# Adaptive-norm SSD and windowed-attention block with a product-key expert layer

A Trainium2 kernel in Tile, and a series of changes to it. Each change is traced through the code, then its result is given.

The first phase modulates the input into `hhi`/`hlo` and projects it with three-matmul split products. It runs the SSD branch and the windowed attention, while generators such as `rest` stream the `w_ada` rows between matmul groups. The second phase applies the output projection, `norm1` and the first query columns; the third makes the remaining queries, takes top-16 choices and runs the `dense_u` loop, which also pumps `choose`, `build` and the row fetches for block 0. The last phase multiplies by `vT`, normalizes and stores. PSUM tiles come from the ring `ps` with one buffer per named slot, SBUF tiles from tagged pools, and each slot passes to its next tile only after the last access of the previous one.

## The inputs

The reference program's inputs, by name, type and shape:

~~~text
x: float32 [1, 512, 2048]
c: float32 [1, 2048]
w_ada: float32 [1, 2048, 12288]
b_ada: float32 [1, 12288]
w_in: float32 [1, 2048, 3856]
conv_w: float32 [1, 4, 1536]
conv_b: float32 [1, 1536]
dt_bias: float32 [1, 16]
a_log: float32 [1, 16]
d_skip: float32 [1, 16]
ssm_norm_g: float32 [1, 1024]
attn_sinks: float32 [1, 16]
attn_norm_g: float32 [1, 1024]
w_out: float32 [1, 2048, 2048]
ln1_g: float32 [1, 2048]
ln1_b: float32 [1, 2048]
peer_w_q: float32 [1, 2048, 2048]
peer_sub_keys: float32 [1, 8, 2, 128, 128]
peer_u: float32 [1, 16384, 2048]
peer_v: float32 [1, 16384, 2048]
ln2_g: float32 [1, 2048]
ln2_b: float32 [1, 2048]
~~~

## The kernel

This version passes the check below. Parts that the changes do not touch are left out, as marked.

~~~python
import math
from contextlib import ExitStack, nullcontext
import numpy as np
import concourse.bass as bass
import concourse.tile as tile
from concourse import mybir
from concourse.masks import make_identity
F32 = mybir.dt.float32
F32R = mybir.dt.float32r
F16 = mybir.dt.float16
I32 = mybir.dt.int32
U32 = mybir.dt.uint32
AF = mybir.ActivationFunctionType
ALU = mybir.AluOpType
AX = mybir.AxisListType
PSUM = bass.MemoryType.PSUM
P = 128
S = 512
D = 2048
NK = D // P
NB = S // P
H = 16
ALPHA = 2.0 ** 0.25
EPS = 1e-5
NEG = -1.0e30
LOW = -3.0e38
WAVE = ((0, 4), (4, 4), (8, 4), (12, 4))
SHARE = (4, 4, 8, 8)
RATE_X = 2
RATE_Z = 2.5
RATE_S = 0.6
EARLY_Q = 4
GATE2 = 5
TAIL = ((0, 1, 2, 3), (0, 2), (0,))
G_SCALE = 32768.0
GB = 1
T0 = GB * P
ND = NB - GB
NT = S - T0
U0 = 9
U1 = 112
C_C = 0
C_BADA = 16
C_CW = C_BADA + 64
C_CB = C_CW + 48
C_D = C_CB + 12
C_GS = C_D + 8
C_GA = C_GS + 8
C_L1G = C_GA + 8
C_L1B = C_L1G + 16
NCOL = C_L1B + 16
def make_plan():
    plan = [[] for _ in range(P)]
    def spread(kind, b, steps, t0, t1):
        done = 0
        for i in range(t0, t1):
            want = -(-steps * (i + 1 - t0) // (t1 - t0))
            plan[i].append((kind, b, want - done))
            done = want
    spread("c", 0, 18, 0, U0 - 1)
# ... lines 61 to 69 left out
class Tags:
    def __init__(self, pool, default=2, **bufs):
        self.pool, self.default, self.bufs, self.alias = pool, default, bufs, {}
    def tile(self, shape, dt, name, tag):
        tag = self.alias.get(tag, tag)
        return self.pool.tile(shape, dt, name=name, tag=tag, bufs=self.bufs.get(tag, self.default))
class Ring:
    def __init__(self):
        self.slots, self.turn = {}, {}
    def add(self, pool, tag, *names):
        self.slots.setdefault(tag, []).extend((pool, n) for n in names)
    def tile(self, shape, dt, name, tag):
        n = self.turn.get(tag, 0)
        self.turn[tag] = n + 1
        pool, slot = self.slots[tag][n % len(self.slots[tag])]
        return pool.tile(shape, dt, name=name, tag=slot, bufs=1)
def body(ctx, tc, I, out, dbg=None):
    nc = tc.nc
    V, A, G, T = nc.vector, nc.scalar, nc.gpsimd, nc.tensor
    def dump(name, ap):
        if dbg is not None and name in dbg:
            nc.sync.dma_start(dbg[name], ap)
    ps = Ring()
    psp = ctx.enter_context(tc.tile_pool(name="psp", bufs=1, space=PSUM))
# ... lines 94 to 98 left out
    const = ctx.enter_context(tc.tile_pool(name="const", bufs=1))
    hp = ctx.enter_context(tc.tile_pool(name="hp", bufs=1))
    stp = ctx.enter_context(tc.tile_pool(name="stp", bufs=1))
# ... lines 102 to 106 left out
    cols = const.tile([P, NCOL], F32, name="cols")
    nc.sync.dma_start(cols, I["cols"])
    smallr = const.tile([P, 48], F32, name="smallr")
    nc.scalar.dma_start(smallr, I["small"].to_broadcast([P, 48]))
    ident = const.tile([P, P], F32, name="ident")
    make_identity(nc, ident)
    ones = const.tile([P, P], F32, name="ones")
    G.memset(ones, 1.0)
    triu = const.tile([P, P], F32, name="triu")
    G.affine_select(triu, ones, pattern=[[1, P]], compare_op=ALU.is_ge, fill=0.0, base=0, channel_multiplier=-1)
    iota = const.tile([P, P], F32, name="iota")
    G.iota(iota, pattern=[[1, P]], base=0, channel_multiplier=0, allow_small_or_imprecise_dtypes=True)
    iota16 = const.tile([P, P], F16, name="iota16")
    V.tensor_copy(iota16, iota)
    shift1 = const.tile([P, 16], F32, name="shift1")
    scale1 = const.tile([P, 16], F32, name="scale1")
    shift2 = const.tile([P, 16], F32, name="shift2")
    scale2 = const.tile([P, 16], F32, name="scale2")
    cs = const.tile([P, 16], F32, name="cs")
# ... lines 126 to 131 left out
    ct_ = const.tile([P, 16], F32, name="ct_")
    ch = const.tile([P, 16], F32, name="ch")
# ... lines 134 to 136 left out
    def split(st, raw, shape, tag, gain=None):
        hi = st.tile(shape, F32R, name="hi", tag=tag + "hi")
        lo = st.tile(shape, F32R, name="lo", tag=tag + "lo")
        return hi, lo, split_into(hi, lo, raw, gain)
    def split_into(hi, lo, raw, gain=None):
        if gain is None:
            A.copy(hi, raw)
            return V.tensor_tensor(lo, raw, hi.bitcast(F32), ALU.subtract)
        else:
            A.activation(hi, raw, AF.Copy, scale=gain)
            return V.scalar_tensor_tensor(lo, raw, gain, hi.bitcast(F32), ALU.mult, ALU.subtract)
    def mm3(ps, lh, ll, rh, rl, start, stop):
        T.matmul(ps, lh, rh, start=start, stop=False)
        T.matmul(ps, lh, rl, start=False, stop=False)
        return T.matmul(ps, ll, rh, start=False, stop=stop)
    def rsq(pool, v, n, scale, tag):
        b = pool.tile([P, n], F32, name="rb", tag=tag + "b")
        t = pool.tile([P, n], F32, name="rt", tag=tag + "t")
        w = pool.tile([P, n], F32, name="rw", tag=tag + "w")
        V.tensor_scalar(b, v, scale, EPS, ALU.mult, ALU.add)
        A.sqrt(w, b)
        V.reciprocal(t, w)
        V.tensor_tensor(w, t, t, ALU.mult)
        V.tensor_tensor(w, w, b, ALU.mult)
        V.tensor_scalar(w, w, -0.5, 1.5, ALU.mult, ALU.add)
        V.tensor_tensor(t, t, w, ALU.mult)
        return t
    def ada(st, ps, ac, m, slot, dst, plus=None, pieces=((0, 1024), (1024, 1024))):
        for c0, w in pieces:
            n = 1024 // w
            acc = ac.tile([P, w], F32, name="acc", tag="ada")
            for k0 in range(0, 16, n):
                raw = st.tile([P, n, w], F32, name="wa", tag="raw" if (w == 512 and k0 // n % 2) else "rawa")
                nc.sync.dma_start(raw, I["w_ada"][k0 * P:(k0 + n) * P, m * D + c0:m * D + c0 + w].rearrange(
                    "(k p) c -> p k c", p=P))
                for kt in range(k0, k0 + n):
                    with tc.issue_after(pace[0]):
                        if kt == 0:
                            V.tensor_scalar(acc, raw[:, 0, :], cs[:, 0:1], None, ALU.mult)
                        else:
                            V.scalar_tensor_tensor(acc, raw[:, kt - k0, :], cs[:, kt:kt + 1], acc, ALU.mult, ALU.add)
                yield
            if plus is not None:
                pc = ps.tile([P, 512], F32, name="pc", tag="pc")
                for j in range(w // P):
                    T.matmul(pc[:, j:j + 1], acc[:, j * P:(j + 1) * P], ones[:, 0:1], start=True, stop=True)
                d0, dn = c0 // P, w // P
                V.scalar_tensor_tensor(dst[:, d0:d0 + dn], pc[:, :dn], plus,
                                       cols[:, C_BADA + slot * 16 + d0:C_BADA + slot * 16 + d0 + dn], ALU.add, ALU.add)
                continue
            for j in range(w // 512):
                osl = slice(c0 + j * 512, c0 + (j + 1) * 512)
                row = ac.tile([1, 512], F32, name="grow", tag="pre")
                nc.scalar.dma_start(row, I["bg"][slot:slot + 1, osl])
                pc = ps.tile([P, 512], F32, name="pc", tag="pc")
                T.matmul(pc[0:1, :], ones[:, 0:1], acc[:, j * 512:(j + 1) * 512], start=True, stop=True)
                V.tensor_tensor(row, pc[0:1, :], row, ALU.add)
                nc.scalar.dma_start(dst[:, osl], row)
    def run(gen):
        for _ in gen:
            pass
    pace = [None]
    def pump(gen, n):
        for _ in range(n):
            if next(gen, gen) is gen:
                return
    with ExitStack() as sa:
        mx = sa.enter_context(tc.tile_pool(name="mx", bufs=1))
        rt = Tags(sa.enter_context(tc.tile_pool(name="rt", bufs=2)), bT=1, cT=1, xdt=1, btok=1, cbm=1, hst=1, sc=1, sq=1, ada=1)
        win = I["w_in"]
        hhi = hp.tile([P, NK, S], F32R, name="hhi", tag="ahi")
        hlo = hp.tile([P, NK, S], F32R, name="hlo", tag="alo")
        turn = [0]
        def early(m, slot, dst, plus, d0, n):
            w, c0, step = n * P, d0 * P, 16 // n
            mv = SHARE[d0 // 4]
            acc = rt.tile([P, w], F32, name="acc", tag="ada")
            pc = ps.tile([P, 512], F32, name="pc", tag="pc")
            for k0 in range(0, NK, step):
                pool, tag = ((rt, "xdt"), (rt, "sc"), (mx, "ya0"), (mx, "ya1"))[turn[0] % 4]
                turn[0] += 1
                raw = pool.tile([P, step, w], F32, name="wa", tag=tag)
                nc.sync.dma_start(raw, I["w_ada"][k0 * P:(k0 + step) * P, m * D + c0:m * D + c0 + w].rearrange(
                    "(k p) c -> p k c", p=P))
                for k in range(step):
# ... lines 222 to 226 left out
                    else:
                        V.scalar_tensor_tensor(acc, raw[:, k, :], cs[:, kk:kk + 1], acc, ALU.mult, ALU.add)
                yield
            row = rt.tile([1, w], F32, name="erow", tag="pre")
            A.copy(row, pc[0:1, :w])
            for j in range(n):
                T.matmul(pc[:, j:j + 1], acc[:, j * P:(j + 1) * P], ones[:, 0:1], start=True, stop=False)
                T.matmul(pc[:, j:j + 1], row[:, j * P:(j + 1) * P], ones[0:1, 0:1], start=False, stop=True)
            V.scalar_tensor_tensor(dst[:, d0:d0 + n], pc[:, :n], plus,
                                   cols[:, C_BADA + slot * 16 + d0:C_BADA + slot * 16 + d0 + n], ALU.add, ALU.add)
        def ada1(d0, n):
            yield from early(1, 1, scale1, 1.0, d0, n)
            yield from early(0, 0, shift1, 0.0, d0, n)
        def modulate(d0, n):
            for k in range(d0, d0 + n):
                xr = rt.tile([P, S], F32, name="xr", tag="t0")
                nc.scalar.dma_start(xr, I["xT"][:, k, :])
                A.activation(xr, xr, AF.Identity, scale=scale1[:, k:k + 1], bias=shift1[:, k:k + 1])
                split_into(hhi[:, k, :], hlo[:, k, :], xr)
        def partgemm(src, ps_tile, k0, n, tag="raw"):
            raw = st.tile([P, n, P], F32, name="wi", tag=tag)
            nc.sync.dma_start(raw, src[:, k0:k0 + n, :])
            hi, lo, ins = split(st, raw, [P, n, P], "w")
            pace[0] = ins.ins
            for k in range(n):
                kk = k0 + k
                mm3(ps_tile, hi[:, k, :], lo[:, k, :], hhi[:, kk, :], hlo[:, kk, :], kk == 0, kk == NK - 1)
        def colgemm(src, ps_tile, rate):
            for half in range(2):
                partgemm(src, ps_tile, half * 8, 8)
                due[0] += rate
                pump(rest, int(due[0]))
                due[0] -= int(due[0])
        def modrest():
            yield from ada(st, ps, rt, 2, 0, g1s)
            yield from ada(st, ps, rt, 4, 3, scale2, 1.0)
            yield from ada(st, ps, rt, 3, 2, shift2, 0.0, ((0, 1024),))
        rest = modrest()
        due = [0.0]
        yssd = mx.tile([P, 8, S], F32, name="yssd")
        hcw = mx.tile([P, 60], F32, name="hcw")
        V.tensor_scalar(hcw, cols[:, C_CW:C_CW + 60], 0.5, None, ALU.mult)
        def conv_silu(ci, pst, dst):
            pre = rt.tile([P, S + 3], F32, name="pre", tag="pre")
            G.memset(pre[:, 0:3], 0.0)
            A.copy(pre[:, 3:], pst)
            u = rt.tile([P, S], F32, name="cu", tag="t0")
            A.activation(u, pst, AF.Identity, scale=hcw[:, ci * 4 + 3:ci * 4 + 4], bias=hcw[:, 48 + ci:49 + ci])
            for w in range(3):
                V.scalar_tensor_tensor(u, pre[:, w:w + S], hcw[:, ci * 4 + w:ci * 4 + w + 1], u, ALU.mult, ALU.add)
            th = rt.tile([P, S], F32, name="th", tag="t1")
            A.activation(th, u, AF.Tanh)
            V.scalar_tensor_tensor(dst, th, 1.0, u, ALU.add, ALU.mult)
        gt_ = {}
        def group_tiles(g):
            gt_["bT"] = rt.tile([P, S], F32, name="bT", tag="bT")
            gt_["cT"] = rt.tile([P, S], F32, name="cT", tag="cT")
            return [gt_["bT"], gt_["cT"]] + [yssd[:, g * 4 + j, :] for j in range(4)]
        dsts = group_tiles(0)
        kT = mx.tile([P, P + S], F32, name="kT")
        G.memset(kT[:, :P], 0.0)
        pieces = WAVE
        run(ada1(*pieces[0]))
        modulate(*pieces[0])
        wave = [ps.tile([P, 512], F32, name=f"pw{i}", tag=("acc", "acc", "s", "s", "po", "m", "m")[i]) for i in range(7)]
        for q, (d0, n) in enumerate(pieces):
            end = q + 1 == len(pieces)
            ahead = iter(()) if end else ada1(*pieces[q + 1])
            for i in range(7):
                partgemm(win[i if i < 6 else 12], wave[i], d0, n, ("raw", "rawa")[i % 2])
                pump(ahead, 1)
                if end and i < 6:
                    conv_silu(i, wave[i], dsts[i])
                elif end:
                    A.copy(kT[:, P:], wave[i])
            if not end:
                run(ahead)
                modulate(*pieces[q + 1])
        vtok = mx.tile([P, NB, P], F32, name="vtok")
        dt = mx.tile([P, NB, H], F32, name="dt")
        pv = [ps.tile([P, 512], F32, name=f"pv{b}", tag="ssmm"[b]) for b in range(NB)]
        for qd in range(4):
            raw = st.tile([P, 4, 256], F32, name="wv", tag="raw")
# ... lines 310 to 319 left out
        sp = [mx.tile([P, NB, H], F32, name=f"sp{i}") for i in range(4)]
# ... lines 321 to 334 left out
        an = mx.tile([P, H], F32, name="an")
        A.activation(an, smallr[:, H:2 * H], AF.Exp)
        da = mx.tile([P, NB, H], F32, name="da")
        V.scalar_tensor_tensor(da, dt, -1.0, an[:, None, :].to_broadcast([P, NB, H]), ALU.mult, ALU.mult)
        acol = mx.tile([P, NB, H], F32, name="acol")
        dte = mx.tile([P, NB, H], F32, name="dte")
        cd = mx.tile([P, NB, H], F32, name="cd")
        daf = da.rearrange("p c h -> p (c h)")
        pc = ps.tile([P, 512], F32, name="pc", tag="m")
# ... lines 344 to 350 left out
        pr = ps.tile([P, 512], F32, name="pr", tag="m")
        for b in range(NB):
            T.matmul(pr[:H, b * P:(b + 1) * P], da[:, b, :], triu, start=True, stop=True)
        asplit = mx.tile([P, S], F32R, name="asplit")
        pick = mx.tile([P, H], F32R, name="pick")
# ... lines 356 to 360 left out
        def ssd_tokens(i):
            g = ssd["g"]
            src = ssd["bT"] if i == 0 else yssd[:, g * 4 + i - 2, :]
            pt = ps.tile([P, 512], F32, name="pt", tag="m")
            for b in range(NB):
                T.transpose(pt[:, b * P:(b + 1) * P], src[:, b * P:(b + 1) * P], ident)
            if i == 0:
                btok, cbm = ssd["btok"], ssd["cbm"]
                V.tensor_copy(btok.rearrange("p c n -> p (c n)"), pt)
                pcb = ps.tile([P, 512], F32, name="pcb", tag="m")
# ... lines 371 to 381 left out
        def ssd_begin(g, bT, cT):
            ssd.update(g=g, bT=bT, cT=cT)
            ssd["xdt"] = rt.tile([P, NB, S], F32, name="xdt", tag="xdt")
            ssd["btok"] = rt.tile([P, NB, P], F32, name="btok", tag="btok")
            ssd["cbm"] = rt.tile([P, NB, P], F32, name="cbm", tag="cbm")
            ssd["hst"] = rt.tile([P, 3, S], F32, name="hst", tag="hst")
        def ssd_states():
            g, xdt, hst = ssd["g"], ssd["xdt"], ssd["hst"]
            for b in range(NB - 1):
                xd = rt.tile([P, S], F32, name="xd", tag="t0")
                V.tensor_tensor(xd.rearrange("p (r q) -> p r q", q=64), xdt[:, b, :].rearrange("p (r q) -> p r q", q=64),
                                dte[:, b, g * 8:g * 8 + 8].unsqueeze(2).to_broadcast([P, 8, 64]), ALU.mult)
                pst = ps.tile([P, 512], F32, name="pst", tag="m")
# ... lines 395 to 397 left out
                else:
                    hm = rt.tile([P, S], F32, name="hm", tag="t1")
# ... lines 400 to 403 left out
        def ssd_heads(j):
            g, xdt, hst, cbm, cT = ssd["g"], ssd["xdt"], ssd["hst"], ssd["cbm"], ssd["cT"]
            py = ps.tile([P, 512], F32, name="py", tag="po")
            for r in range(2):
                h = g * 8 + j * 2 + r
                pa = ps.tile([P, 512], F32, name="par", tag="s")
                T.matmul(pa, pick[:48, h:h + 1].to_broadcast([48, P]), asplit[:48, :], start=True, stop=True)
                e = rt.tile([P, S], F32, name="e", tag="e")
# ... lines 412 to 415 left out
                ct = rt.tile([P, 3 * P], F32, name="ct", tag="ct")
# ... lines 417 to 420 left out
                for b in range(NB):
                    sl = slice(b * P, (b + 1) * P)
                    T.matmul(py[r * 64:(r + 1) * 64, sl], xdt[:, b, hs], e[:, sl], start=True, stop=b == 0)
                    if b > 0:
                        T.matmul(py[r * 64:(r + 1) * 64, sl], hst[:, b - 1, hs], ct[:, (b - 1) * P:b * P], start=False, stop=True)
            yv = yssd[:, g * 4 + j, :]
            V.scalar_tensor_tensor(yv, yv, cols[:, C_D + g * 4 + j:C_D + g * 4 + j + 1], py, ALU.mult, ALU.add)
# ... lines 428 to 431 left out
        for n, i in enumerate((2, 3, 4, 5, 0, 1)):
            if n == 4:
                dsts = group_tiles(1)
            pa = ps.tile([P, 512], F32, name="pa", tag="acc")
            colgemm(win[6 + i], pa, RATE_X)
            conv_silu(6 + i, pa, dsts[i] if i < 2 else yssd[:, 2 + i, :])
            if n < 4:
                ssd_heads(n)
        ya = [mx.tile([P, 4, S], F32, name=f"ya{i}", tag=f"ya{i}") for i in range(2)]
        yatt = [ya[i // 4][:, i % 4, :] for i in range(8)]
        mask = mx.tile([P, 2, 256], F32, name="mask")
# ... lines 443 to 447 left out
        rsum = mx.tile([P, 8], F32, name="rsum")
        G.memset(rsum, 0.0)
        def square_sum(c, y):
            sq = rt.tile([P, S], F32, name="sq", tag="sq")
            A.activation(sq, y, AF.Square)
            pc = ps.tile([P, 512], F32, name="pq", tag="m")
            for b in range(NB):
                T.matmul(pc[:, b:b + 1], sq[:, b * P:(b + 1) * P], ones[:, 0:1], start=True, stop=True)
            V.tensor_tensor(rsum[:, c:c + NB], rsum[:, c:c + NB], pc[:, 0:NB], ALU.add)
        probs = {}
        def scores(i):
            pa = ps.tile([P, 512], F32, name="pa", tag="acc")
            colgemm(win[13 + i], pa, RATE_Z)
            q = rt.tile([P, S], F32, name="q", tag="t1")
            A.copy(q, pa)
            sc = rt.tile([P, NB, 2, 256], F32, name="sc", tag="xdt" if i % 2 else "sc")
            for b0 in (0, 2):
                pS = [ps.tile([P, 512], F32, name=f"pS{r}", tag="s") for r in range(2)]
                for b in (b0, b0 + 1):
                    for r in range(2):
                        rs = slice(r * 64, (r + 1) * 64)
                        T.matmul(pS[r][:, (b - b0) * 256:(b - b0 + 1) * 256], q[rs, b * P:(b + 1) * P],
                                 kT[rs, b * P:b * P + 256], start=True, stop=True)
                mk = mask if b0 == 0 else mask[:, 1:2, :].to_broadcast([P, 2, 256])
                for r in range(2):
                    V.scalar_tensor_tensor(sc[:, b0:b0 + 2, r, :], pS[r].rearrange("p (b k) -> p b k", b=2), 0.125,
                                           mk, ALU.mult, ALU.add)
            mm = rt.tile([P, NB, 2], F32, name="mm", tag="mm")
# ... lines 476 to 478 left out
            es = rt.tile([P, NB, 2], F32, name="es", tag="es")
# ... lines 480 to 482 left out
            sm = rt.tile([P, NB, 2], F32, name="sm", tag="sm")
# ... lines 484 to 490 left out
        def values(i):
            sc, sm = probs.pop(i)
            po = ps.tile([P, 512], F32, name="po", tag="po")
            for b in range(NB):
                pp = ps.tile([P, 512], F32, name="pp", tag="m")
                for r in range(2):
                    V.tensor_scalar(sc[:, b, r, :], sc[:, b, r, :], sm[:, b, r:r + 1], None, ALU.mult)
                    for kb in range(2):
                        if b == 0 and kb == 0:
                            continue
                        T.transpose(pp[:, (r * 2 + kb) * P:(r * 2 + kb + 1) * P], sc[:, b, r, kb * P:(kb + 1) * P], ident)
                pT = rt.tile([P, 4, P], F32, name="pT", tag="e")
                if b == 0:
                    A.copy(pT[:, 1, :], pp[:, P:2 * P])
                    A.copy(pT[:, 3, :], pp[:, 3 * P:4 * P])
                else:
                    A.copy(pT.rearrange("p a l -> p (a l)"), pp)
                for r in range(2):
                    od = po[r * 64:(r + 1) * 64, b * P:(b + 1) * P]
                    vs = slice(r * 64, (r + 1) * 64)
                    if b > 0:
                        T.matmul(od, vtok[:, b - 1, vs], pT[:, r * 2, :], start=True, stop=False)
                    T.matmul(od, vtok[:, b, vs], pT[:, r * 2 + 1, :], start=b == 0, stop=True)
            V.tensor_copy(yatt[i], po)
            square_sum(4, yatt[i])
        def gate(i):
            pa = ps.tile([P, 512], F32, name="pa", tag="acc")
            colgemm(win[21 + i], pa, RATE_Z)
            zh = rt.tile([P, S], F32, name="zh", tag="t0")
            th = rt.tile([P, S], F32, name="zt", tag="t1")
            A.activation(zh, pa, AF.Copy, scale=0.5)
            A.activation(th, pa, AF.Tanh, scale=0.5)
            V.scalar_tensor_tensor(th, th, 1.0, zh, ALU.add, ALU.mult)
            V.tensor_tensor(yssd[:, i, :], yssd[:, i, :], th, ALU.mult)
            square_sum(0, yssd[:, i, :])
# ... lines 526 to 535 left out
        for i in range(1, 8):
            scores(i)
            values(i - 1)
            if i != 4:
                gate(i if i < 4 else i - 1)
        values(7)
        gate(7)
        run(rest)
        rms = const.tile([P, 8], F32, name="rms")
        V.tensor_copy(rms, rsq(rt, rsum, 8, 1.0 / 1024, "q"))
# ... lines 546 to 550 left out
    keep = ctx.enter_context(tc.tile_pool(name="keep", bufs=1))
    h2t = keep.tile([P, D], F32, name="h2t")
    gacc = keep.tile([P, D], F32, name="gacc")
    exi = keep.tile([P, P], I32, name="exi")
    adot = keep.tile([P, P], F32, name="adot")
    gw0 = keep.tile([P, P], F32, name="gw0")
    ps.slots["acc"] = [(psp, f"b{n}") for n in range(6)]
    ps.slots["m"] = ps.slots["pc"] = [(psp, "b6"), (psp, "b7")]
    h2hi, h2lo = hhi, hlo
    def colgemm2(src, ps_tile, c0, c1=S):
        for half in range(2):
            raw = st.tile([P, 8, P], F32, name="wu", tag="raw")
            nc.sync.dma_start(raw, src[:, half * 8:half * 8 + 8, :])
            hi, lo, ins = split(st, raw, [P, 8, P], "w")
            pace[0] = ins.ins
            for k in range(8):
                kk = half * 8 + k
                mm3(ps_tile, hi[:, k, :], lo[:, k, :], h2hi[:, kk, c0:c1], h2lo[:, kk, c0:c1], kk == 0, kk == NK - 1)
        return hi, lo, ins
    with ExitStack() as sb:
        xb = sb.enter_context(tc.tile_pool(name="xb", bufs=1))
        rt = Tags(sb.enter_context(tc.tile_pool(name="rtB", bufs=2)), t1=5, ada=1)
        g1 = xb.tile([P, D], F32, name="g1")
        xres = xb.tile([P, NB, D], F32, name="xres")
        stats = xb.tile([P, NB, 4, 6], F32, name="stats")
        mv = xb.tile([P, NB, 2], F32, name="mv")
        st.slots["rawa"] = [(xb, "ra0"), (xb, "ra1")]
        gc = xb.tile([P, 16], F32, name="gc")
        bc = xb.tile([P, 16], F32, name="bc")
        shifting = ada(st, ps, rt, 3, 2, shift2, 0.0, ((1024, 1024),))
        def queries(hc):
            pa = ps.tile([P, 512], F32, name="pq", tag="acc")
            colgemm2(I["w_q"][hc], pa[:, :2 * P], 0, 2 * P)
            A.copy(gacc[:, hc * S:hc * S + 2 * P], pa[:, :2 * P])
        def norm1(b):
            V.bn_aggr(mv[:, b, :], stats[:, b, :, :])
            rs = rsq(rt, mv[:, b, 1:2], 1, 1.0, "l")
            sl = slice(b * P, (b + 1) * P)
            for q in range(4):
                xq = xres[:, b, q * 512:(q + 1) * 512]
                V.tensor_scalar(xq, xq, mv[:, b, 0:1], rs[:, 0:1], ALU.subtract, ALU.mult)
                pt = ps.tile([P, 512], F32, name="pt", tag="m")
                for k in range(4):
                    T.transpose(pt[:, k * P:(k + 1) * P], xres[:, b, (q * 4 + k) * P:(q * 4 + k + 1) * P], ident)
                hT = rt.tile([P, 4, P], F32, name="hT", tag="hT")
                for k in range(4):
                    kk = q * 4 + k
                    if k < 3:
                        A.activation(hT[:, k, :], pt[:, k * P:(k + 1) * P], AF.Identity,
                                     scale=gc[:, kk:kk + 1], bias=bc[:, kk:kk + 1])
                    else:
                        V.tensor_scalar(hT[:, k, :], pt[:, k * P:(k + 1) * P], gc[:, kk:kk + 1], bc[:, kk:kk + 1],
                                        ALU.mult, ALU.add)
                hi, lo = h2hi[:, q * 4:q * 4 + 4, sl], h2lo[:, q * 4:q * 4 + 4, sl]
                A.copy(hi, hT)
                G.tensor_tensor(lo, hT, hi.bitcast(F32), ALU.subtract)
                if b < GB:
                    pb = ps.tile([P, 512], F32, name="pb", tag="m")
                    for k in range(4):
                        T.transpose(pb[:, k * P:(k + 1) * P], hT[:, k, :], ident)
                    A.copy(h2t[:, q * 512:(q + 1) * 512], pb)
            nc.scalar.dma_start(xns[b], xres[:, b, :])
        for tbs, dc in [(t, d) for t in ((0, 1), (2, 3)) for d in range(4)]:
            dsl = slice(dc * 512, (dc + 1) * 512)
            t1 = {}
            for half in (1, 0):
                pa = {b: ps.tile([P, 512], F32, name=f"po{b}", tag="acc") for b in tbs}
                for q in range(4):
                    raw = st.tile([P, 2, 512], F32, name="wo", tag="raw")
                    nc.sync.dma_start(raw, I["w_out"][dc, half * 2 + q // 2][:, q % 2 * 2:q % 2 * 2 + 2, :])
                    hi, lo, ins = split(st, raw, [P, 2, 512], "w")
                    pace[0] = ins.ins
                    for b in tbs:
                        sl = slice(b * P, (b + 1) * P)
                        for k in range(2):
                            kk = (1 - half) * 8 + q * 2 + k
                            mm3(pa[b], hhi[:, kk, sl], hlo[:, kk, sl], hi[:, k, :], lo[:, k, :],
                                q == 0 and k == 0, q == 3 and k == 1)
                    if dc or tbs[0]:
                        due[0] += RATE_S
                        pump(shifting, int(due[0]))
                        due[0] -= int(due[0])
                if tbs[0] and dc == 3 and half == 0:
                    for hc in range(EARLY_Q):
                        queries(hc)
                if half == 1:
                    if tbs[0] == 0:
                        nc.scalar.dma_start(g1[:, dsl], g1s[0:1, dsl].to_broadcast([P, 512]))
                    for b in tbs:
                        nc.scalar.dma_start(xres[:, b, dsl], I["x"][b * P:(b + 1) * P, dsl])
                for b in tbs:
                    if half == 1:
                        t1[b] = rt.tile([P, 512], F32, name="t1", tag="t1")
# ... lines 644 to 651 left out
            if tbs[0] and dc == 0:
                run(shifting)
                V.tensor_tensor(gc, cols[:, C_L1G:C_L1G + 16], scale2, ALU.mult)
                V.tensor_tensor(bc, cols[:, C_L1B:C_L1B + 16], scale2, ALU.mult)
# ... lines 656 to 659 left out
    yg = Tags(ctx.enter_context(tc.tile_pool(name="yg", bufs=1)), row=3, gl=2)
    pending, count = [], [0]
    def consume(after):
        n, row = pending.pop(0)
        e = n % P
        if n == P:
            A.activation(adot, adot, AF.Gelu)
            V.tensor_tensor(adot, adot, gw0, ALU.mult)
        with tc.issue_after(after):
            if n < P:
                V.scalar_tensor_tensor(gacc, row, 1.0, h2t, ALU.mult, ALU.mult, accum_out=adot[:, e:e + 1])
            elif e == 0:
                V.tensor_scalar(gacc, row, adot[:, 0:1], None, ALU.mult)
            else:
                V.scalar_tensor_tensor(gacc, row, adot[:, e:e + 1], gacc, ALU.mult, ALU.add)
    def fetch(pace, after, lag):
        while len(pending) > lag:
            consume(after)
        if count[0] == 2 * P:
            while pending:
                consume(after)
            return
        n = count[0]
        count[0] += 1
        row = yg.tile([P, D], F32, name="row", tag="row")
        G.tensor_copy(row[:, 0:1], pace)
        G.indirect_dma_start(out=row, out_offset=None, in_=I["u" if n < P else "v"],
                             in_offset=bass.IndirectOffsetOnAxis(ap=exi[:, n % P:n % P + 1], axis=0))
        pending.append((n, row))
    stq = ctx.enter_context(tc.tile_pool(name="stq", bufs=1))
    st.add(stq, "raw", "r4", "r5")
# ... lines 691 to 693 left out
    with ExitStack() as sc_:
        sel = sc_.enter_context(tc.tile_pool(name="sel", bufs=1))
        rt = Tags(sc_.enter_context(tc.tile_pool(name="rtC", bufs=2)), best=1, pos=1, gsm=1, pf=1, gq=1, oj=4,
                  qT=3, gb=1, tr0=1, tr1=1, tr2=1, gf0=1, gf1=1, gf2=1)
        rt.alias = {"ada": "gq", "pre": "qT", "oi": "qT", "keyT": "oj", "o1": "oj", "pu": "oj"}
        vals = sel.tile([P, NB, 16, 16], F32, name="vals")
        idx = sel.tile([P, NB, 16, 16], F32, name="idx")
        gate2 = ada(st, ps, rt, 5, 1, g2s)
        def top16(dv, di, src, n):
            s2 = rt.tile([P, 256], F32, name="s2", tag="s2")
            V.max(dv[:, 0:8], src)
            V.max_index(di[:, 0:8], dv[:, 0:8], src)
            V.match_replace(out=s2[:, :n], in_to_replace=dv[:, 0:8], in_values=src, imm_value=LOW)
            V.max(dv[:, 8:16], s2[:, :n])
            V.max_index(di[:, 8:16], dv[:, 8:16], s2[:, :n])
        lrow = []
        for n in range(2):
            r = yg.tile([P, D], F32, name="lrow", tag="row")
            nc.scalar.dma_start(r, I["rows"][n:n + 1, :].to_broadcast([P, D]))
            lrow.append(r)
        for b in range(NB):
            xr = yg.tile([P, D], F32, name="xr", tag="row")
# ... lines 716 to 719 left out
        for hc in range(16):
            pa = ps.tile([P, 512], F32, name="pa", tag="acc")
            c0 = 2 * P if hc < EARLY_Q else 0
            colgemm2(I["w_q"][hc], pa[:, c0:], c0)
            if hc >= GATE2:
                pump(gate2, 3)
            keyT = rt.tile([P, P], F32, name="keyT", tag="keyT")
            nc.scalar.dma_start(keyT, I["keysT"][:, hc, :])
            qT = gacc[:, hc * S:hc * S + S] if hc < EARLY_Q else rt.tile([P, S], F32, name="qT", tag="qT")
            A.copy(qT[:, c0:], pa[:, c0:])
            pS = ps.tile([P, 512], F32, name="pS", tag="m")
            iu = rt.tile([P, NB, 16], U32, name="iu", tag="iu")
            for b in range(NB):
                T.matmul(pS[:, b * P:(b + 1) * P], qT[:, b * P:(b + 1) * P], keyT, start=True, stop=True)
            for b in range(NB):
                top16(vals[:, b, hc, :], iu[:, b, :], pS[:, b * P:(b + 1) * P], P)
            V.tensor_copy(idx[:, :, hc, :], iu)
        dump("vals", vals)
        dump("idx", idx)
        run(gate2)
        gw = sel.tile([P, NB, P], F32, name="gw")
        isel = sel.tile([P, NB, P], F32, name="isel")
        jsel = sel.tile([P, NB, P], F32, name="jsel")
        def second_topk(b):
            vv = vals[:, b, :, :].rearrange("p (h c) k -> p h c k", c=2)
            ii = idx[:, b, :, :].rearrange("p (h c) k -> p h c k", c=2)
            best = rt.tile([P, 8, 16], F32, name="best", tag="best")
            pos = rt.tile([P, 8, 16], U32, name="pos", tag="pos")
            for h in range(8):
                cand = rt.tile([P, 16, 16], F32, name="cand", tag="cand")
                V.tensor_tensor(cand, vv[:, h, 0, :].unsqueeze(2).to_broadcast([P, 16, 16]),
                                vv[:, h, 1, :][:, None, :].to_broadcast([P, 16, 16]), ALU.add)
                top16(best[:, h, :], pos[:, h, :], cand.rearrange("p a b -> p (a b)"), 256)
                yield
            pu = rt.tile([P, 8, 16], U32, name="pu", tag="pu")
            pf = rt.tile([P, 8, 16], F32, name="pf", tag="pf")
            for which, (dst, op, arg) in enumerate(((isel, ALU.logical_shift_right, 4), (jsel, ALU.bitwise_and, 15))):
                V.tensor_scalar(pu, pos, arg, None, op)
                V.tensor_copy(pf, pu)
                for h in range(8):
                    eq = rt.tile([P, 16, 16], F32, name="eq", tag="cand")
# ... lines 761 to 764 left out
                    if h % 2:
                        yield
            if b < GB:
                V.scalar_tensor_tensor(exi, isel[:, b, :], 128.0, jsel[:, b, :], ALU.mult, ALU.add)
            gb = (gw0 if b < GB else gw[:, b, :]).rearrange("p (h k) -> p h k", k=16)
            V.tensor_tensor(gb, best, best[:, :, 0:1].to_broadcast([P, 8, 16]), ALU.subtract)
            A.activation(gb, gb, AF.Exp)
            sm = rt.tile([P, 8], F32, name="gsm", tag="gsm")
            V.tensor_reduce(sm, gb, AX.X, ALU.add)
            V.reciprocal(sm, sm)
            V.tensor_tensor(gb, gb, sm.unsqueeze(2).to_broadcast([P, 8, 16]), ALU.mult)
            yield
        def build_g(b):
            tr = []
            for n, src in enumerate((isel, jsel, gw)):
                pt = ps.tile([P, 512], F32, name="ptg", tag="m")
                T.transpose(pt[:, :P], src[:, b, :], ident)
                t = rt.tile([P, P], F32, name=f"tr{n}", tag=f"tr{n}")
# ... lines 783 to 787 left out
            g16 = rt.tile([P, P], F16, name="g16", tag="gb")
            ghi = rt.tile([P, P], F32, name="ghi", tag="gf0")
# ... lines 790 to 794 left out
            def onehots(k):
                oj = rt.tile([P, 2, P], F16, name="oj", tag="oj")
                oi = rt.tile([P, 2, 2, P], F16, name="oi", tag="oi")
                for tt in range(2):
                    t = k * 2 + tt
                    A.activation(oj[:, tt, :], iota16, AF.Abs, bias=jT[:, t:t + 1])
                    for n in range(2):
                        V.tensor_scalar(oi[:, tt, n, :], iota16, iT[:, t:t + 1], parts[n][:, t:t + 1], ALU.is_equal, ALU.mult)
                A.activation(oj, oj, AF.Relu, scale=-1.0, bias=ones[:, 0:1])
                return oj, oi
            def gather(k, oj, oi, pg):
                for tt in range(2):
                    for n in range(2):
                        T.matmul(pg[:, (k % 2 * 2 + tt) * P:(k % 2 * 2 + tt + 1) * P], oj[:, tt, :], oi[:, tt, n, :],
                                 start=n == 0, stop=n == 1)
            def keep_g(k, pg):
                t4 = k // 2
                if t4 % 8 == 0:
                    gq[0] = rt.tile([P, P, 32], F32, name="gq", tag="gq")
                A.activation(gq[0][:, :, t4 % 8 * 4:t4 % 8 * 4 + 4], pg.rearrange("p (t i) -> p i t", t=4), AF.Copy,
                             scale=1.0 / G_SCALE)
                if t4 % 8 == 7:
                    nc.scalar.dma_start(gds[(b - GB) * 4 + t4 // 8].rearrange("g j i t -> j g (i t)"),
                                        gq[0].rearrange("p (g i) t -> p g (i t)", i=4))
            hot, pgs = {}, {}
            for k in range(64 + 2):
                if k < 64:
                    hot[k] = onehots(k)
                if 0 <= k - 1 < 64:
                    if (k - 1) % 2 == 0:
                        pg = ps.tile([P, 512], F32, name="pg", tag="m")
                    gather(k - 1, *hot.pop(k - 1), pg)
                    pgs[k - 1] = pg
                if k >= 2 and (k - 2) % 2 == 1:
                    keep_g(k - 2, pgs.pop(k - 2))
                yield
        def dense_u(i):
            pa = ps.tile([P, 512], F32, name="pa", tag="acc")
            hl = colgemm2(I["uT"][i], pa[:, :NT], T0)
            gl = yg.tile([P, NT], F32, name="gl", tag="gl")
            A.activation(gl, pa[:, :NT], AF.Gelu)
            nc.scalar.dma_start(gas[i], gl)
            return hl
        choose = [second_topk(b) for b in range(NB)]
        build = [build_g(b) for b in range(GB, NB)]
        plan = make_plan()
        for i in range(U1):
            hl = dense_u(i)
            for kind, b, n in plan[i]:
                pump(choose[b] if kind == "c" else build[b - GB], n)
            if i >= U0:
                for _ in range(1 + (i % 10 == 9)):
                    fetch(hl[1].bitcast(F32)[:, 0, 0:1], hl[2].ins, 1)
        for gen in choose + build:
            run(gen)
    with ExitStack() as sv:
        rt = Tags(sv.enter_context(tc.tile_pool(name="rtD", bufs=2)))
        wv = sv.enter_context(tc.tile_pool(name="wv", bufs=1))
        wp3 = wv.tile([P, 2, 4, NT], F32R, name="wp3")
        fst = wv.tile([P, NB, 4, 6], F32, name="fst")
        fmv = wv.tile([P, NB, 2], F32, name="fmv")
        slots = [wp3]
        def weights(gi):
            w = rt.tile([P, 4, NT], F32, name="w", tag="w")
            nc.scalar.dma_start(w, gas[gi * 4:gi * 4 + 4].rearrange("i j t -> j i t"))
            gt = rt.tile([P, NT // 32, 4, 32], F32, name="gt", tag="gt")
            nc.scalar.dma_start(gt.rearrange("p q i t -> p q (i t)"), gds[:, gi].rearrange("q j i t -> j q (i t)"))
            wr = w.rearrange("p i (q t) -> p q i t", t=32)
            for i in range(4):
                V.tensor_tensor(wr[:, :, i, :], wr[:, :, i, :], gt[:, :, i, :], ALU.mult)
            wp = slots[gi % 3]
            split_into(wp[:, 0], wp[:, 1], w)
            return wp
        def finish(b, y, spread):
            V.bn_aggr(fmv[:, b, :], fst[:, b, :, :])
            q = rsq(rt, fmv[:, b, 1:2], 1, 1.0, "f")
            for hf in range(4):
                sl = slice(hf * 512, (hf + 1) * 512)
                V.scalar_tensor_tensor(y[:, sl], y[:, sl], fmv[:, b, 0:1], l2g[:, sl], ALU.subtract, ALU.mult)
                if hf in spread:
                    A.activation(y[:, sl], y[:, sl], AF.Copy, scale=q[:, 0:1])
                    G.tensor_tensor(y[:, sl], y[:, sl], l2b[:, sl], ALU.add)
                else:
                    V.scalar_tensor_tensor(y[:, sl], y[:, sl], q[:, 0:1], l2b[:, sl], ALU.mult, ALU.add)
                eng = nc.sync if hf % 2 else nc.scalar
                eng.dma_start(out[b * P:(b + 1) * P, sl], y[:, sl])
        def big(src):
            r = yg.tile([P, D], F32, name="big", tag="row")
            nc.scalar.dma_start(r, src)
            return r
# ... lines 885 to 891 left out
        yacc = hp.tile([P, NB, D], F32, name="yacc", tag="ahi")
        l2g = yacc[:, ND, :]
        wpr = hp.tile([P, 2, 2, 4, NT], F32R, name="wpr", tag="alo")
# ... lines 895 to 898 left out
        for sg in range(16):
            last = sg == 15
            for dc in range(4):
                dsl = slice(dc * 512, (dc + 1) * 512)
                pa = [ps.tile([P, 512], F32, name=f"pv{b}", tag="acc") for b in range(ND)]
                final = last and dc == 3
                hls = []
                for part in range(2):
                    gi = sg * 2 + part
                    hl = []
                    for n in range(2):
                        raw = st.tile([P, 2, 512], F32, name="wvv", tag="raw")
                        nc.sync.dma_start(raw, I["vT"][gi, dc][:, 2 * n:2 * n + 2, :])
                        if final and part + n == 2:
                            hi = rt.tile([P, 2, 512], F32R, name="hi", tag="w")
                            lo = rt.tile([P, 2, 512], F32R, name="lo", tag="gt")
# ... lines 915 to 933 left out
                for b in range(ND):
# ... lines 935 to 946 left out
                    if last:
                        t = rt.tile([P, 512], F32, name="tl", tag="lrow")
# ... lines 949 to 955 left out
                    if sg == 14:
                        r = rt.tile([P, 512], F32, name="rs", tag="lrow")
# ... lines 958 to 1019 left out
def kernel(**inputs):
# ... lines 1021 to 1024 left out
    aps = {n: nc.dram_tensor(n, t.shape, mybir.dt.from_np(t.dtype), kind="ExternalInput").ap()
           for n, t in arrays.items()}
    out = nc.dram_tensor("out", (S, D), F32, kind="ExternalOutput").ap()
# ... lines 1028 to 1033 left out
~~~

## The check

Each version is built for the chip and then run in the instruction-level simulator with its race detector on. The run must end, and the outputs must be finite and agree with the reference within bounds. A version can fail by a data race (a PSUM bank conflict among them), a semaphore race, a deadlock, NaN or inf, wrong values, a read of memory that it has not written, or a refusal by the build. The simulator fills memory that was never written with NaN and refuses most reads of bytes that still belong to an earlier tile. Tile gives a tile its slot at its first write; tiles of one tag take their slots in the order in which the code first writes them, while other ready work may be reordered; a deadlock over slots is found when the kernel is built.

## Change 1, to the kernel above

~~~diff
--- before.py
+++ after.py
@@ -30,7 +30,6 @@
 RATE_Z = 2.5
 RATE_S = 0.6
 EARLY_Q = 4
-GATE2 = 5
 TAIL = ((0, 1, 2, 3), (0, 2), (0,))
 G_SCALE = 32768.0
 GB = 1
@@ -263,6 +262,28 @@
             yield from ada(st, ps, rt, 3, 2, shift2, 0.0, ((0, 1024),))
         rest = modrest()
         due = [0.0]
+        def gate2_row():
+            for half in range(2):
+                acc = mx.tile([P, 1024], F32, name="g2acc", tag="g2acc")
+                for k in range(NK):
+                    raw = mx.tile([P, 1024], F32, name="g2raw", tag="g2raw")
+                    c0 = 5 * D + half * 1024
+                    nc.sync.dma_start(raw, I["w_ada"][k * P:(k + 1) * P, c0:c0 + 1024])
+                    if k == 0:
+                        G.tensor_scalar(acc, raw, cs[:, 0:1], None, ALU.mult)
+                    else:
+                        G.tensor_scalar(raw, raw, cs[:, k:k + 1], None, ALU.mult)
+                        G.tensor_tensor(acc, acc, raw, ALU.add)
+                    yield
+                for j in range(2):
+                    osl = slice(half * 1024 + j * 512, half * 1024 + (j + 1) * 512)
+                    row = rt.tile([1, 512], F32, name="grow", tag="pre")
+                    nc.scalar.dma_start(row, I["bg"][1:2, osl])
+                    pc = ps.tile([P, 512], F32, name="pc", tag="pc")
+                    T.matmul(pc[0:1, :], ones[:, 0:1], acc[:, j * 512:(j + 1) * 512], start=True, stop=True)
+                    V.tensor_tensor(row, pc[0:1, :], row, ALU.add)
+                    nc.scalar.dma_start(g2s[:, osl], row)
+        gate2 = gate2_row()
         yssd = mx.tile([P, 8, S], F32, name="yssd")
         hcw = mx.tile([P, 60], F32, name="hcw")
         V.tensor_scalar(hcw, cols[:, C_CW:C_CW + 60], 0.5, None, ALU.mult)
@@ -460,6 +481,7 @@
             colgemm(win[13 + i], pa, RATE_Z)
             q = rt.tile([P, S], F32, name="q", tag="t1")
             A.copy(q, pa)
+            pump(gate2, 3)
             sc = rt.tile([P, NB, 2, 256], F32, name="sc", tag="xdt" if i % 2 else "sc")
             for b0 in (0, 2):
                 pS = [ps.tile([P, 512], F32, name=f"pS{r}", tag="s") for r in range(2)]
@@ -519,6 +541,7 @@
             zh = rt.tile([P, S], F32, name="zh", tag="t0")
             th = rt.tile([P, S], F32, name="zt", tag="t1")
             A.activation(zh, pa, AF.Copy, scale=0.5)
+            pump(gate2, 2)
             A.activation(th, pa, AF.Tanh, scale=0.5)
             V.scalar_tensor_tensor(th, th, 1.0, zh, ALU.add, ALU.mult)
             V.tensor_tensor(yssd[:, i, :], yssd[:, i, :], th, ALU.mult)
@@ -541,6 +564,7 @@
         values(7)
         gate(7)
         run(rest)
+        run(gate2)
         rms = const.tile([P, 8], F32, name="rms")
         V.tensor_copy(rms, rsq(rt, rsum, 8, 1.0 / 1024, "q"))
         for i in range(8):
@@ -698,7 +722,6 @@
         rt.alias = {"ada": "gq", "pre": "qT", "oi": "qT", "keyT": "oj", "o1": "oj", "pu": "oj"}
         vals = sel.tile([P, NB, 16, 16], F32, name="vals")
         idx = sel.tile([P, NB, 16, 16], F32, name="idx")
-        gate2 = ada(st, ps, rt, 5, 1, g2s)
         def top16(dv, di, src, n):
             s2 = rt.tile([P, 256], F32, name="s2", tag="s2")
             V.max(dv[:, 0:8], src)
@@ -721,8 +744,6 @@
             pa = ps.tile([P, 512], F32, name="pa", tag="acc")
             c0 = 2 * P if hc < EARLY_Q else 0
             colgemm2(I["w_q"][hc], pa[:, c0:], c0)
-            if hc >= GATE2:
-                pump(gate2, 3)
             keyT = rt.tile([P, P], F32, name="keyT", tag="keyT")
             nc.scalar.dma_start(keyT, I["keysT"][:, hc, :])
             qT = gacc[:, hc * S:hc * S + S] if hc < EARLY_Q else rt.tile([P, S], F32, name="qT", tag="qT")
@@ -736,7 +757,6 @@
             V.tensor_copy(idx[:, :, hc, :], iu)
         dump("vals", vals)
         dump("idx", idx)
-        run(gate2)
         gw = sel.tile([P, NB, P], F32, name="gw")
         isel = sel.tile([P, NB, P], F32, name="isel")
         jsel = sel.tile([P, NB, P], F32, name="jsel")
~~~

The change computes the `g2s` row in a new generator, `gate2_row`, with GpSimd accumulation, advanced from `scores` and `gate` and followed by `run(gate2)`, in place of the `ada` generator stepped in the query loop. Two things are to be checked: whether `g2acc`, `g2raw` and the `pre` and `pc` slots pass between users without circular waits, and whether both halves of `g2s` are completely written before its first read.

`g2acc` and `g2raw` are single buffers of `mx` that only `gate2_row` names. Each of its 32 steps loads `raw`, reads it on GpSimd and yields, so every load after the first waits for a read coded before it. The second half's first write of `acc` waits for the first half's two matmuls. `row` (tag `pre`, two buffers) and `pc` are opened, read and stored within one `j`, with no `yield` between, so a paused generator holds neither. What `scores` or `gate` itself has just opened at a pump, `q` or `pa` and `zh`, is closed by lines that take nothing from the generator. All waits point backwards in the code. GpSimd touches SBUF only; `pc` is read by `V`.

The offsets `half * 1024 + j * 512` are 0, 512, 1024 and 1536, four stores of 512 columns with bias row `bg[1:2]`. The generator ends on its 33rd call, and `run(gate2)` makes every call still missing. That line stands before the `keep` pool, ahead of where the kernel's own `run(gate2)` stood, so every reader of `g2s` still follows all four stores.

Verdict: it passes the check.

Result: the version passed the check.

## Change 2, on top of change 1

~~~diff
--- before.py
+++ after.py
@@ -481,7 +481,6 @@
             colgemm(win[13 + i], pa, RATE_Z)
             q = rt.tile([P, S], F32, name="q", tag="t1")
             A.copy(q, pa)
-            pump(gate2, 3)
             sc = rt.tile([P, NB, 2, 256], F32, name="sc", tag="xdt" if i % 2 else "sc")
             for b0 in (0, 2):
                 pS = [ps.tile([P, 512], F32, name=f"pS{r}", tag="s") for r in range(2)]
@@ -541,7 +540,6 @@
             zh = rt.tile([P, S], F32, name="zh", tag="t0")
             th = rt.tile([P, S], F32, name="zt", tag="t1")
             A.activation(zh, pa, AF.Copy, scale=0.5)
-            pump(gate2, 2)
             A.activation(th, pa, AF.Tanh, scale=0.5)
             V.scalar_tensor_tensor(th, th, 1.0, zh, ALU.add, ALU.mult)
             V.tensor_tensor(yssd[:, i, :], yssd[:, i, :], th, ALU.mult)
~~~

The change removes the `pump(gate2, ...)` calls from `scores` and `gate`, so that `gate2_row` is advanced only by `run(gate2)` after `run(rest)`. Two things are to be checked: whether that one call carries both halves through to their writes of `g2s`, and whether `g2acc`, `g2raw` and the `pre` and `pc` slots can be handed on when all steps are issued back to back.

`run` is `for _ in gen`, so it resumes the generator until it ends. Each half yields 16 times; the 17th resume passes through the first half's `j` loop and starts the second, and the 33rd passes through the second's `j` loop and ends. The four stores go to columns 0, 512, 1024 and 1536 of `g2s`, 512 wide each, so all 2048 are coded before `rms` and before any later phase.

Issued back to back, the 32 loads share the one `g2raw`: each after the first waits for the previous step's GpSimd read, which needs only `acc`, `cs` and data already loaded. The second half's first `G.tensor_scalar(acc, ...)` waits for two matmuls into `pc`. Each `pc` is emptied by `V.tensor_tensor(row, pc[0:1, :], row, ALU.add)` before the next is opened. The four `row` tiles use the two `pre` buffers, the third waiting for the first one's store. `run(rest)` stands just before, so `ada` has no `row` or `pc` left open, and the `conv_silu` calls that use `pre` are coded earlier. Every wait is on an instruction coded earlier, so the steps run one after another to the end.

Verdict: it passes the check.

Result: the version passed the check.

## Change 3, on top of change 1

~~~diff
--- before.py
+++ after.py
@@ -591,6 +591,7 @@
                 kk = half * 8 + k
                 mm3(ps_tile, hi[:, k, :], lo[:, k, :], h2hi[:, kk, c0:c1], h2lo[:, kk, c0:c1], kk == 0, kk == NK - 1)
         return hi, lo, ins
+    early_q = []
     with ExitStack() as sb:
         xb = sb.enter_context(tc.tile_pool(name="xb", bufs=1))
         rt = Tags(sb.enter_context(tc.tile_pool(name="rtB", bufs=2)), t1=5, ada=1)
@@ -603,9 +604,10 @@
         bc = xb.tile([P, 16], F32, name="bc")
         shifting = ada(st, ps, rt, 3, 2, shift2, 0.0, ((1024, 1024),))
         def queries(hc):
-            pa = ps.tile([P, 512], F32, name="pq", tag="acc")
-            colgemm2(I["w_q"][hc], pa[:, :2 * P], 0, 2 * P)
-            A.copy(gacc[:, hc * S:hc * S + 2 * P], pa[:, :2 * P])
+            if hc % 2 == 0:
+                early_q.append(ps.tile([P, 512], F32, name="pq", tag="acc"))
+            at = hc % 2 * 2 * P
+            colgemm2(I["w_q"][hc], early_q[-1][:, at:at + 2 * P], 0, 2 * P)
         def norm1(b):
             V.bn_aggr(mv[:, b, :], stats[:, b, :, :])
             rs = rsq(rt, mv[:, b, 1:2], 1, 1.0, "l")
@@ -682,7 +684,7 @@
             if tbs[0] and dc == 1:
                 norm1(1)
     yg = Tags(ctx.enter_context(tc.tile_pool(name="yg", bufs=1)), row=3, gl=2)
-    pending, count = [], [0]
+    pending, count, gacc = [], [0], h2t
     def consume(after):
         n, row = pending.pop(0)
         e = n % P
~~~

The change leaves the results of `queries` in PSUM tiles listed in `early_q`, two per tile, instead of copying them to `gacc`, and later binds the name `gacc` to `h2t`. Two things are to be checked: whether `qT` holds the first `2 * P` query columns for each `hc < EARLY_Q`, and whether `h2t` keeps its values until the last `consume` that reads it as an input.

`queries` now ends with `colgemm2` into `early_q[-1][:, at:at + 2 * P]`. `early_q` is a new name that no line reads back, so those results never leave PSUM. The query loop is untouched: for `hc < EARLY_Q`, `c0` is 256, `qT` is `gacc[:, hc * S:hc * S + S]`, and `A.copy(qT[:, c0:], pa[:, c0:])` fills columns 256 to 511 only. `gacc` is `h2t` here, so columns 0 to 255, which the matmuls of `b` 0 and 1 take as queries, hold block 0's hidden state. Those scores are wrong for tokens 0 to 255, yet finite, since `norm1` wrote all of `h2t`.

The same four copies overwrite 4 × 256 = 1024 of the 2048 columns of `h2t` before the first `consume`. Then, for `n < P`, `consume` writes its product to `gacc` and reads `h2t`, one buffer: after the first call `h2t` holds `row * h2t`, and each later dot product multiplies into that. All of `adot` for block 0 is wrong. The query fault is met first, because `fetch` starts only in the `dense_u` loop. The output is finite and wrong.

Verdict: it gives wrong values.

Result: the version gave wrong values.

~~~text
output 0 (1, 512, 2048): relative error 5.221e-02 (under 2e-2 is asked for); farthest at (0, 69, 1749): -2.745669364929199 for -5.3644118309021
~~~

## Change 4, to the kernel above

~~~diff
--- before.py
+++ after.py
@@ -30,7 +30,7 @@
 RATE_Z = 2.5
 RATE_S = 0.6
 EARLY_Q = 4
-GATE2 = 5
+GATE2 = (30, 100)
 TAIL = ((0, 1, 2, 3), (0, 2), (0,))
 G_SCALE = 32768.0
 GB = 1
@@ -721,8 +721,6 @@
             pa = ps.tile([P, 512], F32, name="pa", tag="acc")
             c0 = 2 * P if hc < EARLY_Q else 0
             colgemm2(I["w_q"][hc], pa[:, c0:], c0)
-            if hc >= GATE2:
-                pump(gate2, 3)
             keyT = rt.tile([P, P], F32, name="keyT", tag="keyT")
             nc.scalar.dma_start(keyT, I["keysT"][:, hc, :])
             qT = gacc[:, hc * S:hc * S + S] if hc < EARLY_Q else rt.tile([P, S], F32, name="qT", tag="qT")
@@ -736,7 +734,6 @@
             V.tensor_copy(idx[:, :, hc, :], iu)
         dump("vals", vals)
         dump("idx", idx)
-        run(gate2)
         gw = sel.tile([P, NB, P], F32, name="gw")
         isel = sel.tile([P, NB, P], F32, name="isel")
         jsel = sel.tile([P, NB, P], F32, name="jsel")
~~~

The change sets `GATE2` to a pair and removes both the `pump(gate2, 3)` in the query loop and the `run(gate2)` after it, while the generator is still created. Two things are to be checked: whether every remaining use of `GATE2` accepts a pair, and whether every element of `g2s` that a later phase reads has been written by then.

`GATE2` was compared in one printed place, `if hc >= GATE2`, and the diff deletes that line. The pair `(30, 100)` is therefore compared with no integer, and the name is only bound. Nothing fails there.

`gate2 = ada(st, ps, rt, 5, 1, g2s)` still stands. `ada` contains `yield`, so the call makes a generator and executes none of its body; the body runs only under `next`, through `pump` or `run`. The diff removes both `pump(gate2, 3)` and `run(gate2)`, and the loop after `dense_u` drains `choose + build` only. The generator is stepped zero times out of the 33 that it needs.

The stores to `g2s` are `nc.scalar.dma_start(dst[:, osl], row)` inside that body, four slices of 512 columns. None is issued, so 0 of 2048 columns are written. The other `ada` calls store to `g1s`, `scale2` and `shift2`. A later phase that reads `g2s` thus receives the fill of unwritten memory in every element, which in the simulator is NaN.

Verdict: it produces NaN or inf.

Result: the version produced NaN or inf.

~~~text
NonfiniteError: g2s_92 has 262144 nan elements, 100%
~~~
